# A change to a kernel

A Trainium2 kernel in raw Bass. Each change is traced through the code before it is run; then its result is given, and at the end why.

## The inputs

From the reference program:

~~~python
D_MODEL = 2048
BATCH = 1
SEQ = 256
DEPTH = 1
SB_HEADS = 8
SB_HEAD_DIM = 128
SB_WIDTH = SB_HEADS * SB_HEAD_DIM
Q_BLOCK = 128
S5_WIDTH = 1024
S5_GROUP = 16
S5_GROUPS = S5_WIDTH // S5_GROUP
S5_STATE = 64
ML_HEADS = 4
ML_HEAD_DIM = 256
ML_WIDTH = ML_HEADS * ML_HEAD_DIM
ML_CHUNK = 64
ML_CONV = 4
N_GROUPS = 4
EXPERTS_PER_GROUP = 8
N_EXPERTS = N_GROUPS * EXPERTS_PER_GROUP
TOP_K = 2
EXPERT_FF = 256
EPS = 1e-6
IN_SIZES = (SB_WIDTH, SB_WIDTH, SB_WIDTH,
            S5_WIDTH,
            ML_WIDTH, ML_WIDTH, ML_WIDTH, ML_WIDTH,
            ML_HEADS, ML_HEADS,
            D_MODEL, D_MODEL, D_MODEL)
IN_COLS = sum(IN_SIZES)
HEAD_DIM = 128
BRANCH_WIDTH = D_MODEL // 2
N_BRANCH = 3
PLE_DIM = 256
NORM_EPS = 1e-6
LRU_BLOCK = 64
LRU_BLOCKS = BRANCH_WIDTH // LRU_BLOCK
CONV_WIDTH = 4
LRU_C = 8.0
NSA_HEADS = BRANCH_WIDTH // HEAD_DIM
NSA_KV_HEADS = 2
NSA_GROUP = NSA_HEADS // NSA_KV_HEADS
NSA_KV_WIDTH = NSA_KV_HEADS * HEAD_DIM
CMP_BLOCK = 32
def setup_inputs(seed=0):
    out = dict(first_inputs(seed))
    for name, value in second_inputs(seed + 1).items():
        if name != "x":
            out[name + "_2"] = value
    return out
def setup_inputs(seed=0):
    import zlib
    import numpy as np
    out = dict(_drawn_inputs(seed))
    spreads = {}
    factors = {'norm_mix_g': 8.0,
     'norm_moe_g': 5.444,
     'final_g': 3.04,
     'b_ada': 2.825,
     'ml_conv': 4.292,
     'ml_i_bias': 47.757,
     'ml_f_bias': 3.688,
     's5_lam_re': 64.0,
     's5_lam_im': 63.056,
     's5_log_dt': 64.0,
     's5_b_re': 64.0,
     's5_b_im': 64.0,
     's5_c_re': 64.0,
     's5_c_im': 64.0,
     's5_w_glu': 6.478,
     'moe_b_group': 8.0,
     'moe_b_router': 6.919,
     'ln_gain_2': 3.398,
     'conv_b_2': 2.718,
     'lru_ba_2': 42.013,
     'lru_bx_2': 32.702,
     'cmp_pos_2': 8.0,
     'nsa_q_gain_2': 8.0,
     'nsa_k_gain_2': 8.0,
     'fox_q_gain_2': 8.0,
     'fox_k_gain_2': 8.0,
     'ple_gain_2': 8.0}
    for name, (base, spread) in spreads.items():
        noise = np.random.default_rng([zlib.crc32(name.encode()), seed]).standard_normal(out[name].shape)
        drawn = base * np.exp(spread * noise) if base else spread * noise
        out[name] = jnp.asarray(drawn.astype(out[name].dtype))
    for name, factor in factors.items():
        out[name] = (out[name] * factor).astype(out[name].dtype)
    return out
~~~

## The kernel

This version passes the check below. Parts that the changes do not touch are left out, as marked.

~~~python
import concourse.bass as bass
from concourse import mybir
F32 = mybir.dt.float32
F32R = mybir.dt.float32r
ALU = mybir.AluOpType
ACT = mybir.ActivationFunctionType
AX = mybir.AxisListType.X
ds = bass.ds
P = 128
T = 256
D = 2048
DT = D // P
# ... lines 13 to 15 left out
CH = 16 * P
EPS = 1e-6
MAGIC = 1.5 * 2.0 ** 23
# ... lines 19 to 21 left out
ML_SCALE = 256 ** -0.5
N_EXP, N_GRP, PER_GRP = 32, 4, 8
CAP = 32
N_OVER = 15
TEAM = 4
# ... lines 27 to 33 stand in the diff
RING = 8
RING_ORDER = [2, 3, 0, 1, 6, 7, 4, 5]
N_CMP, CMP_PAD = 15, 16
N_SB = 32
PHASES = [("p_sb", 8), ("g_sb", 8), ("glu", 4), ("g_sb2", 8), ("p_s5", 8), ("g_s5", 16), ("mlif", 1),
          ("ml", 32), ("p_ml", 8), ("g_ml", 16), ("wout", 16), ("router", 1), ("kv", 12), ("bf", 1), ("cmp", 8), ("nsa", 32), ("p_a", 8), ("g_a", 16), ("p_b", 8), ("g_b", 16),
          ("fox", 32), ("p_c", 8), ("g_c", 16), ("wout2", 16), ("ple", 2), ("pgate", 16)]
BASE, NMAIN = {}, 0
for _name, _n in PHASES:
    BASE[_name] = NMAIN
# ... lines 44 to 47 left out
def over(p):
# ... lines 49 to 70 left out
VC, NV = {}, 0
for _name, _n in VECS:
    VC[_name] = NV
# ... lines 74 to 89 left out
def slot(a, i=0, per=1):
    return a % 4, a // 4 + i * per
def build(nc, dr):
    B0 = 16512
    top = [B0]
    def sb(name, shape, dt=F32, at=None):
        size = 4
        for s in shape[1:]:
            size *= s
        size = (size + 31) // 32 * 32
        if at is None:
            at = top[0]
            top[0] += size
        return nc.alloc_sbuf_tensor_at(name, shape, dt, offset=at)
    stage = sb("stage", [P, 4, CH])
# ... lines 105 to 107 left out
    over_lo = sb("over_lo", [P, 2, CH], at=B0 + RING * CH * 4)
# ... lines 109 to 114 left out
    xa = sb("xa", [P, DT, T], at=XH0)
    ident = sb("ident", [P, P])
    ones = sb("ones", [P, P])
    vec = sb("vec", [P, NV])
    mod = sb("mod", [P, 96])
# ... lines 120 to 122 left out
    vtmp = sb("vtmp", [P, 56])
    rinv = sb("rinv", [P, T])
    foxf = sb("foxf", [P, T])
    rms_red = sb("rms_red", [P, T])
# ... lines 127 to 129 left out
    END = nc.sbuf_usable_end
# ... lines 131 to 154 left out
    ar = Area(D0 + 16384, M0)
# ... lines 156 to 160 left out
    ar = Area(M0, S0)
# ... lines 162 to 164 left out
    ar = Area(S0, END)
# ... lines 166 to 170 left out
    ar = Area(S0 + 8192, S0 + 8192 + 6144)
    for n, s in [("y5sg", [P, 2, 2 * T]), ("sg", [P, 2, T])]:
        A[n] = ar("A_" + n, s)
    ar = Area(D0 + 16384, M0)
    B = {}
    for n, s in [("raw", [P, 4, T + 4]), ("cv", [P, 4, T]), ("v", [P, 2, T]), ("so", [P, 2, T]), ("vtok", [P, 2, T])]:
        B[n] = ar("B_" + n, s)
    ar = Area(S0, END)
# ... lines 179 to 182 left out
    ar = Area(D0 + 16384, M0)
    for n in ["li", "lf", "e", "l", "b", "g", "m", "t"]:
        B[n] = ar("B_r" + n, [P, T])
# ... lines 186 to 188 left out
    side_row = [sb(f"side_row{u}", [P, CH], at=at) for u, at in enumerate(side_at)]
    ar = Area(S0, END)
    R = {}
    for n, s in [("bias", [P, 64]), ("L", [P, 2, 64]), ("gmax", [P, 2]), ("eg", [P, 2, 4]), ("gsum", [P, 2]),
                 ("ginv", [P, 2]), ("g4a", [P, 2, 4, 4]), ("g4b", [P, 2, 4, 4]), ("oh", [P, 2, 4]),
# ... lines 194 to 215 stand in the diff
    xt_lo = sb("xt_lo", [P, 2, D], F32R, at=M0)
    xt32 = sb("xt32", [P, 2, D], at=D0 + 16384)
# ... lines 218 to 226 stand in the diff
    over_end2 = sb("over_end2", [P, 2, CH], at=M0)
    ar = Area(D0, M0)
    C = {}
    for n, s, dt in [("kvraw", [P, 12, T], F32), ("kvsq", [P, 4, T], F32), ("xr", [P, 32, 32], F32),
                     ("xrh", [P, 32, 32], F32R), ("xrl", [P, 32, 32], F32R), ("hidc", [P, 4, 32], F32), ("cw2", [P, 4, P], F32),
                     ("pos", [P, 2, 32], F32), ("bf", [P, T], F32)]:
        C[n] = ar("C_" + n, s, dt)
    for i, at in enumerate((S0, S0 + 4096)):
        C[("vrh", "vrl")[i]] = sb("C_" + ("vrh", "vrl")[i], [P, 32, 32], F32R, at=at)
    hid_rows = sb("hid_rows", [32, 2, T], at=S0 + 16384)
    ar = Area(M0, S0)
# ... lines 238 to 240 left out
    ar = Area(S0, END)
# ... lines 242 to 246 left out
    ar = Area(D0 + 16384, M0)
    E = {}
# ... lines 249 to 251 left out
    ar = Area(S0, END)
# ... lines 253 to 256 left out
    ar = Area(S0 + 16384, END)
# ... lines 258 to 260 left out
    acc = nc.alloc_psum_tensor("acc", [P, 4, 512], F32)
    wk = nc.alloc_psum_tensor("wk", [P, 4, 512], F32)
# ... lines 263 to 265 left out
    row_ready = nc.alloc_semaphore("row_ready")
    ada_sum = nc.alloc_semaphore("ada_sum")
# ... lines 268 to 280 left out
    chunk_done = nc.alloc_semaphore("chunk_done")
    sb_done = nc.alloc_semaphore("sb_done")
    sb_evac = nc.alloc_semaphore("sb_evac")
    evac_done = nc.alloc_semaphore("evac_done")
    rms_sq = nc.alloc_semaphore("rms_sq")
    rms_sum = nc.alloc_semaphore("rms_sum")
    rms_var = nc.alloc_semaphore("rms_var")
    rms_sd = nc.alloc_semaphore("rms_sd")
# ... lines 289 to 293 left out
    mod_ready = nc.alloc_semaphore("mod_ready")
# ... lines 295 to 352 left out
    xt_l = nc.alloc_semaphore("xt_l")
    pos_done = nc.alloc_semaphore("pos_done")
    pick_ready = nc.alloc_semaphore("pick_ready")
# ... lines 356 to 362 left out
    over_clear = nc.alloc_semaphore("over_clear")
# ... lines 364 to 378 left out
    rt_d = nc.alloc_semaphore("rt_d")
    rt_a = nc.alloc_semaphore("rt_a")
# ... lines 381 to 416 left out
    def xt_bank(i):
        return (BASE["router"] + 1 + i % 3) % 4
# ... lines 419 to 425 left out
    def _(sp):
# ... lines 427 to 479 left out
    def each(eng, base, n, step, i0=0):
# ... lines 481 to 496 left out
    def _(pool):
        def low(k, q, t=None):
            n = q * 4 + k
            pool.wait_ge(hi_ready, n + 1)
            if not isinstance(n, int) or n >= 2:
                pool.wait_ge(chunk_done, n - 1)
            for part in range(4):
                cs = slice(part * 512, (part + 1) * 512)
                last = pool.tensor_tensor(w_lo[:, k % 2, cs], stage[:, k, cs], w_hi[:, k, cs].bitcast(F32), ALU.subtract)
            last.then_inc(lo_ready, 1)
        pool.wait_ge(sb_done, N_SB)
        pool.wait_ge(rms_lo, 4)
        for k in range(4):
            low(k, 0)
# ... lines 511 to 523 stand in the diff
        pool.memset(over_end2[:], 0.0).then_inc(over_clear, 1)
        each(pool, BASE["kv"], NMAIN - BASE["kv"], low)
    @block.tensor
    def _(pe):
        def mm(o, w, r, start=True, stop=True):
            return pe.matmul(o, w, r, start=start, stop=stop)
        def chunk(k, q, cols, kts, ah, al, mid=None, split=None, merge=None):
# ... lines 531 to 551 left out
            last.then_inc(chunk_done, 1)
# ... lines 553 to 584 left out
        def both(k, q, t=None):
            n = q * 4 + k
            pe.wait_ge(hi_ready, n + 1)
            pe.wait_ge(evac_done, n - 3)
            for t in range(DT):
                pe.matmul(acc[:, k, :], w_hi[:, k, t * P:(t + 1) * P], xhl[:, :, t, :], start=t == 0, stop=False,
                          skip_group_check=True)
            pe.wait_ge(lo_ready, n + 1)
            for t in range(DT):
                last = pe.matmul(acc[:, k, 0:T], w_lo[:, k % 2, t * P:(t + 1) * P], xh[:, t, :], start=False, stop=t == DT - 1,
                                 skip_group_check=True)
            last.then_inc(chunk_done, 1)
        def half(k, q, t=None):
            chunk(k, q, 2, WT, yh, yl)
        def gm(o, w, r, start=False, stop=False):
            return pe.matmul(o, w, r, start=start, stop=stop, skip_group_check=True)
# ... lines 601 to 651 left out
        def side_columns(u):
            v = 2 + u
            pe.wait_ge(row_ready, v + 1)
            for b in range(16):
                last = mm(wk[:, 1, v * 16 + b:v * 16 + b + 1], side_row[u][:, b * P:(b + 1) * P], ones[:, 0:1])
            last.then_inc(ada_sum, 1)
# ... lines 658 to 748 left out
        def stage_b(g, s):
            if s is not None:
# ... lines 751 to 759 left out
                mm(wk[:, 1, :], ones[0:4, :], B["rm"][0:4, :, :]).then_inc(bc_done, 1)
# ... lines 761 to 766 left out
            for j in range(8):
# ... lines 768 to 771 left out
                if j == 1 and s is not None:
# ... lines 773 to 775 left out
                    gm(wk[:, 2, P:T], ones[:], B["stm"][:, T:TRI], stop=True).then_inc(den_done, 1)
# ... lines 777 to 791 left out
        for t in range(16):
            both(*slot(BASE["g_ml"] + t))
            if t == 14:
                side_columns(2)
        for t in range(16):
# ... lines 797 to 821 stand in the diff
                pe.wait_ge(rms_var, 2)
# ... lines 823 to 838 stand in the diff
                n = g * DT + t
                if n >= 2:
                    pe.wait_ge(xg_ready, n - 1)
                if g and t == 1:
                    pe.wait_ge(gT_ready, 3 * g)
                for h in range(2):
                    mm(acc[:, 3 - t % 2, 0:3 * P], xt_hi[:, h, t * P:(t + 1) * P], pick_at[:, h, :], h == 0, False)
                    last = mm(acc[:, 3 - t % 2, 0:3 * P], xt_lo[:, h, t * P:(t + 1) * P], pick_at[:, h, :], False, h == 1)
# ... lines 847 to 888 left out
        def combine(p, i0=0, i1=8):
# ... lines 890 to 893 left out
            for i in range(i0, i1):
# ... lines 895 to 900 left out
                if p == len(TEAMS) - 1 and i >= 3:
                    squares(i - 3)
        def squares(i):
            if not i:
                pe.wait_ge(gains_ready, 1)
            pe.wait_ge(sq_done, 16 + i + 1)
            for t in (2 * i, 2 * i + 1):
                rs = slice(32 * (t % 4), 32 * (t % 4) + 32)
                last = mm(acc[rs, 0, 0:T], R["g2"][:, t, :], sq[:, t, :], t < 4, t >= 12)
# ... lines 910 to 915 stand in the diff
                up_step(0, c - 1)
        pe.wait_ge(xg_ready, DT)
        up_step(0, 3)
        for d in range(TRIPLES):
# ... lines 920 to 1018 left out
        for tt in range(2):
            last = pe.transpose(wk[:, 0, 64 * tt:64 * tt + 24], C["bf"][0:24, tt * P:(tt + 1) * P], ident[0:24, 0:24])
        last.then_inc(c0_p, 1)
        for kv in range(2):
# ... lines 1023 to 1194 left out
        for c in range(2):
# ... lines 1196 to 1200 left out
            for m in range(8):
                o = wk[:, m // 2, (m % 2) * T:(m % 2 + 1) * T]
                for t in range(2):
                    cs = slice((m * 2 + t) * P, (m * 2 + t + 1) * P)
# ... lines 1205 to 1213 left out
    def _(act):
        def fn(o, i, f, **kw):
            return act.activation(o, i, f, **kw)
# ... lines 1217 to 1223 left out
        def step(k, q, evac, more=True):
            act.wait_ge(chunk_done, q * 4 + k + 1)
            evac()
            if more:
                high(k, q + 1)
# ... lines 1229 to 1247 left out
        def side_load(n):
            u, cs = n // 32, slice(n % 2 * (CH // 2), (n % 2 + 1) * (CH // 2))
# ... lines 1250 to 1415 left out
        def stage_b(g, s):
            for j in range(8):
                if s is not None and j == 0:
                    act.wait_ge(dm_arg, s + 1)
                    fn(B["dm"][:], B["dm"][:], ACT.Exp).then_inc(dm_ready, 1)
                    fn(B["emt"][:], wk[:, 1, T:2 * T], ACT.Exp).then_inc(emt_ready, 1)
# ... lines 1422 to 1451 left out
        def scaled_rows(t):
            act.wait_ge(evac_done, BASE["wout"] + t + 1)
            fn(xa[:, t, :], x[:, t, :], ACT.Identity, scale=a2[:, t:t + 1]).then_inc(rms_affine_done, 1)
# ... lines 1455 to 1457 left out
        act.wait_ge(mod_ready, 6)
        for t in range(16):
            wout_step(*slot(BASE["wout"] + t), t, t < 12)
            if t == 12:
                fn(vtmp[:, 12:13], ones[:, 0:1], ACT.Copy).then_inc(hi_ready, 1)
            if t:
# ... lines 1464 to 1488 stand in the diff
                o = acc[:, 3 - t % 2, :].rearrange("p (a c) -> p a c", c=CAP)
                shift = mod[:, 48 + t:49 + t]
                fn(xg[:, :, t, :], o[:, 0:GROUP, :], ACT.Identity, bias=shift)
                fn(xgo[:, :, t, :], o[:, GROUP:GROUP + TEAM, :], ACT.Identity, bias=shift).then_inc(xg_ready, 1)
        def rows_out(p):
            rows = CAP * len(TEAMS[p])
            act.wait_ge(*taken(TEAMS[p][-1], 5))
            if p:
                act.wait_ge(comb_done, 8 * p)
            fn(X["ysb"][0:rows, :], wk[0:rows, :, :].rearrange("p a b -> p (a b)"), ACT.Copy).then_inc(moe_ev, 1)
        over_at = {}
        def over_load(d, c):
            team = TEAMS[triple(d)[2]]
            if (d, c) == (TRIPLES - 1, 5):
                act.wait_ge(*taken(team[-1], 3))
                act.wait_ge(over_clear, 4)
            elif c:
                act.wait_ge(*taken(team[-1], c - 1))
            elif d:
                act.wait_ge(*taken(TEAMS[triple(d - 1)[2]][-1], 5))
# ... lines 1509 to 1518 left out
        act.wait_ge(over_clear, 2)
        over_load(0, 0)
        def silu(p):
            rows = CAP * len(TEAMS[p])
            act.wait_ge(*taken(TEAMS[p][-1], 3))
            if p:
                act.wait_ge(hid_ready, p)
            fn(X["s"][0:rows, :], acc[0:rows, up_bank(p), 0:T], ACT.Silu).then_inc(s_ready, 1)
# ... lines 1527 to 1597 left out
        for kv in range(2):
            for c in range(4):
# ... lines 1600 to 1602 left out
                if c == 3:
                    for ct in range(2):
                        cs = slice(ct * P, (ct + 1) * P)
# ... lines 1606 to 1753 left out
    def _(dve):
        def tt(o, a, b, op):
            return dve.tensor_tensor(o, a, b, op)
        def ts(o, a, s1, op0, s2=None, op1=None):
            return dve.tensor_scalar(o, a, s1, s2, op0, op1) if op1 else dve.tensor_scalar(o, a, s1, None, op0)
        def stt(o, a, s, b, op0, op1):
            return dve.scalar_tensor_tensor(out=o, in0=a, scalar=s, in1=b, op0=op0, op1=op1)
        def cp(o, a):
            return dve.tensor_copy(o, a)
        def red(o, a, op):
            return dve.tensor_reduce(o, a, AX, op)
# ... lines 1765 to 1771 left out
            def next(self):
                self.n += 1
                return self.base + self.n
            def check(self):
                assert self.n == self.per, (self.n, self.per)
        MUL, ADD, SUB, MAX, MIN = ALU.mult, ALU.add, ALU.subtract, ALU.max, ALU.min
# ... lines 1778 to 1802 left out
        done = Count()
# ... lines 1804 to 1817 left out
        ts(s5[:, 8, :], s5[:, 4, :], MAGIC, ADD).then_inc(s5_ready, 1)
        dve.wait_ge(s5_ready, done.next())
        stt(s5[:, 4, :], s5[:, 8, :], -MAGIC, s5[:, 4, :], ADD, SUB).then_inc(s5_ready, 1)
# ... lines 1821 to 1823 left out
        ts(s5[:, 8, :], s5[:, 4, :], 0.25, ADD, MAGIC, ADD).then_inc(s5_ready, 1)
        dve.wait_ge(s5_ready, done.next())
        stt(s5[:, 5, :], s5[:, 8, :], -MAGIC, s5[:, 4, :], ADD, SUB).then_inc(s5_ready, 1)
        dve.wait_ge(s5_ready, done.next())
        ts(s5[:, 5, :], s5[:, 5, :], -0.25, MAX, 0.75, MIN).then_inc(s5b_frac, 1)
# ... lines 1829 to 1842 left out
        dve.reciprocal(s5[:, 11, :], s5[:, 11, :]).then_inc(s5_ready, 1)
# ... lines 1844 to 1854 left out
        tt(s5[:, 0, :], s5[:, 9, :], v("lam_im"), MUL).then_inc(s5_ready, 1)
        dve.wait_ge(s5_ready, done.next())
        tt(s5[:, 13, :], s5[:, 13, :], s5[:, 0, :], SUB).then_inc(s5_ready, 1)
        dve.wait_ge(s5_ready, done.next())
# ... lines 1859 to 1865 stand in the diff
        dve.wait_ge(mod_ready, 1)
        stt(a1[:], mod[:, 16:32], 1.0, vec[:, VC["g_mix"]:VC["g_mix"] + 16], ADD, MUL).then_inc(mod_ready, 1)
        free(0, yl_ready, y5_ready, bu_used, bsc_used)
        split_lo(h32, 0)
        dve.wait_ge(constA_in, 48)
        A_N = 14
        def tables(s):
            b3 = [P, 4, T]
            done = Count(5, s)
            phase = s5[:, 4, ds(s * 4, 4)].unsqueeze(2).to_broadcast(b3)
            tt(A["ph"][:], A["iota"][:].unsqueeze(1).to_broadcast(b3), phase, MUL).then_inc(tab_step, 1)
            dve.wait_ge(tab_step, done.next())
            ts(A["sin"][:], A["ph"][:], MAGIC, ADD).then_inc(tab_step, 1)
            dve.wait_ge(tab_step, done.next())
            stt(A["sin"][:], A["sin"][:], -MAGIC, A["ph"][:], ADD, SUB).then_inc(tab_step, 1)
            dve.wait_ge(tab_step, done.next())
            ts(A["cos"][:], A["ph"][:], 0.25, ADD, MAGIC, ADD).then_inc(tab_step, 1)
            dve.wait_ge(tab_step, done.next())
            stt(A["cos"][:], A["cos"][:], -MAGIC, A["ph"][:], ADD, SUB).then_inc(tab_step, 1)
            dve.wait_ge(tab_step, done.next())
            ts(A["cos"][:], A["cos"][:], -0.25, MAX, 0.75, MIN).then_inc(frac_ready, 1)
        def stage_a(g, s):
# ... lines 1888 to 1893 left out
            stt(A["zm"][:], wk[:, 0, 0:TRI], SB_SCALE, A["mask"][:], MUL, MUL).then_inc(zm_ready, 1)
# ... lines 1895 to 1902 left out
            stt(A["cm"][:, :, 1, :], A["c2"][:, :, 0, :], -1.0, A["c1"][:, :, 1, :], MUL, SUB).then_inc(cm_ready, 1)
# ... lines 1904 to 1972 left out
        def merge_g(g, sg, pt, first=False, t0=0, n=16):
# ... lines 1974 to 2024 left out
        done = Count()
# ... lines 2026 to 2049 left out
        def stage_b(g, s):
            if s is not None:
# ... lines 2052 to 2054 left out
                for st, o, t in ((0, B["dm"][:, 0:T], 0), (1, B["dm"][:, T:TRI], P)):
                    ins = ts(o, wk[:, 1, t:T], B["gcol"][:, ds(s + 4 * st, 1)], ADD, 0.0, MIN)
# ... lines 2057 to 2074 left out
            if s is not None:
# ... lines 2076 to 2081 left out
                tt(B["ad"][:], B["ad"][:], B["emt"][:], MAX).then_inc(vb_ch, 1)
                dve.wait_ge(vb_ch, done.next())
                dve.reciprocal(B["rec"][:], B["ad"][:]).then_inc(vb_ch, 1)
                dve.wait_ge(vb_ch, done.next())
                dve.wait_ge(num_done, s + 1)
                tt(B["y"][:], wk[:, 3, :].rearrange("p (c t) -> p c t", c=2), B["rec"][:].unsqueeze(1).to_broadcast([P, 2, T]), MUL).then_inc(vb_ch, 1)
# ... lines 2088 to 2090 left out
                cp(yh[:, ds(s * 2, 2), :], B["y"][:]).then_inc(vb_ch, 1)
                dve.wait_ge(vb_ch, done.next())
                tt(yl[:, ds(s * 2, 2), :], B["y"][:], yh[:, ds(s * 2, 2), :].bitcast(F32), SUB).then_inc(by_ready, 1)
# ... lines 2094 to 2107 left out
        def add_scaled(k, q, t):
            dve.wait_ge(chunk_done, q * 4 + k + 1)
            stt(x[:, t, :], acc[:, k, 0:T], mod[:, 32 + t:33 + t], x[:, t, :], MUL, ADD).then_inc(evac_done, 1)
        def add_squares(t):
            dve.wait_ge(sq_done, t + 1)
            if t:
                dve.wait_ge(vo_d, t)
                ins = tt(rms_red[:], rms_red[:], wsq[:, t % 2, :], ADD)
            else:
                ins = cp(rms_red[:], wsq[:, 0, :])
            ins.then_inc(vo_d if t < 15 else rms_sq, 1)
        for t in range(16):
            add_scaled(*slot(BASE["wout"] + t), t)
            if t:
                add_squares(t - 1)
            if t == 15:
# ... lines 2124 to 2129 stand in the diff
        dve.reciprocal(rinv[:, 0:2], rinv[:, 0:2]).then_inc(rms_inv, 1)
        dve.wait_ge(rms_inv, 2)
        done = Count()
        L = R["L"]
        dve.wait_ge(chunk_done, BASE["router"] + 1)
        dve.wait_ge(constR_in, 16 * 5)
        cp(R["bias"][:], acc[:, k, 128:192]).then_inc(rt_d, 1)
        dve.wait_ge(rt_d, done.next())
        for h in range(2):
            ins = stt(L[:, h, :], acc[:, k, h * 64:(h + 1) * 64], rinv[:, h:h + 1], R["bias"][:], MUL, ADD)
        ins.then_inc(evac_done, 1)
        dve.wait_ge(evac_done, BASE["router"] + 1)
# ... lines 2142 to 2149 stand in the diff
            tt(a[:], vi, vj, ALU.is_gt).then_inc(rt_d, 1)
            dve.wait_ge(rt_d, done.next())
            tt(b[:], vi, vj, ALU.is_equal).then_inc(rt_d, 1)
            dve.wait_ge(rt_d, done.next())
            for h in range(2):
                ins = tt(b[:, h], b[:, h], tri, MUL)
            ins.then_inc(rt_d, 1)
# ... lines 2157 to 2159 left out
            red(dst[:], a[:], ADD).then_inc(rt_d, 1)
            dve.wait_ge(rt_d, done.next())
        rank(R["oh"], R["g4a"], R["g4b"], Gl, 4, R["tri"][:, 64:80].rearrange("p (j i) -> p j i", j=4))
        ts(R["oh"][:], R["oh"][:], 0.5, ALU.is_lt).then_inc(rt_d, 1)
        dve.wait_ge(rt_d, done.next())
        tt(R["ep"][:], El, R["oh"][:].unsqueeze(3).to_broadcast([P, 2, 4, 8]), MUL).then_inc(rt_d, 1)
        dve.wait_ge(rt_d, done.next())
# ... lines 2167 to 2240 stand in the diff
            for h in range(2):
                for a in range(3):
                    q = TEAM_ORDER[triple(g)[a]]
                    ts(R["pk"][:, h, a * P:(a + 1) * P], R["iota"][:, 0:P], R["off"][:, 0, h, q:q + 1],
                       ALU.is_equal).then_inc(pick_half, 1)
            for h in range(2):
                for a in range(3):
                    q = TEAM_ORDER[triple(g)[a]]
                    dve.wait_ge(pick_half, 6 * g + 3 * h + a + 1)
                    ins = stt(pick_at[:, h, a * P:(a + 1) * P], R["iota"][:, 0:P], R["off"][:, 1, h, q:q + 1],
                              R["pk"][:, h, a * P:(a + 1) * P], ALU.is_equal, ADD)
            ins.then_inc(pick_ready, 1)
        def weigh(p):
            q = TEAM_ORDER[p]
            for w, to_ in ((0, R["pg"]), (1, R["pk2"])):
                for h in range(2):
                    ts(to_[:, h, :], R["iota"][:, 0:P], R["off"][:, w, h, q:q + 1], ALU.is_equal,
                       R["gw"][:, w, h:h + 1], MUL).then_inc(pg_half, 1)
            dve.wait_ge(pg_half, 4 * p + 4)
            tt(R["pg"][:], R["pg"][:], R["pk2"][:], ADD).then_inc(pg_ready, 1)
        def collect(p):
            dve.wait_ge(comb_used, 8 * p)
            for i in range(8):
                dve.wait_ge(comb_done, 8 * p + i + 1)
                for j in range(2):
                    t = 2 * i + j
                    ins = stt(x[:, t, :], wk[:, i % 4, j * T:(j + 1) * T], mod[:, 80 + t:81 + t], x[:, t, :], MUL, ADD)
                if p == len(TEAMS) - 1 and i >= 4:
# ... lines 2269 to 2281 stand in the diff
        ts(eidx[:], R["eid"][:], 1.0 / CAP, MUL).then_inc(slots_ready, 1)
        g_fin = vec[:, VC["g_fin"]:VC["g_fin"] + 16]
        dve.memset(R["g2"][:, :, 0:16], 1.0)
        g_row = g_fin.unsqueeze(2).to_broadcast([P, 16, 16])
        tt(R["g2"][:, :, 16:32], g_row, g_row, MUL)
        for j in range(2):
            red(R["row"][:, j:j + 1], ident[:, 16 * j:P:32], ADD)
# ... lines 2289 to 2295 stand in the diff
            if p:
                dve.wait_ge(turn_done, p)
            tt(X["hid"][0:rows, :], X["s"][0:rows, :], acc[0:rows, up_bank(p), T:2 * T], MUL).then_inc(hid_ready, 1)
        def turned(p):
            rows = CAP * len(TEAMS[p])
            dve.wait_ge(turn_done, p + 1)
            if p:
                dve.wait_ge(*taken(TEAMS[p - 1][-1], 5))
            if p > 1:
                dve.wait_ge(comb_done, 8 * (p - 1))
            cp(X["hT"][:, :, 0:rows], acc[:, 2, 0:T].rearrange("p (a b) -> p a b", a=2)[:, :, 0:rows]).then_inc(hT_ready, 1)
            cp(X["gT"][0:rows, p % 2, :], acc[0:rows, 2, T:2 * T]).then_inc(gT_ready, 1)
# ... lines 2308 to 2333 left out
        dve.wait_ge(comb_used, 8 * (len(TEAMS) - 1) + 4)
        dve.wait_ge(ot_used, 16)
        dve.wait_ge(rms_sum, 4)
# ... lines 2337 to 2343 left out
        def scaled(g):
            for t in range(4 * g, 4 * g + 4):
                ins = stt(hb[:, t, :], x[:, t, :], R["gg"][:, t:t + 1], rms_red[:], MUL, MUL)
# ... lines 2347 to 2361 left out
        done = Count()
# ... lines 2363 to 2431 left out
        def stage_c(g, s):
# ... lines 2433 to 2451 left out
            for i in range(2):
                for tt_ in range(2):
                    ins = stt(C["z"][:, i, below(tt_)], wk[:, i, below(tt_)], C["rq"][:, tt_:tt_ + 1],
# ... lines 2455 to 2458 left out
            for tt_ in range(2):
                ins = stt(C["zc"][:, tt_, :], wk[:, 3, T + 16 * tt_:T + 16 * tt_ + 16], C["rq"][:, tt_:tt_ + 1], C["mcmp"][:, tt_, :], MUL, ADD)
# ... lines 2461 to 2490 left out
            for j in range(4):
                z = C["z"][:, j // 2, below(j % 2)]
                ins = ts(z, z, C["sm"][:, 2 + j:3 + j], MUL)
            ins.then_inc(c_d, 1)
            done.next()
            for j in range(2):
                ins = ts(C["zc"][:, j, :], C["zc"][:, j, :], C["sm"][:, j:j + 1], MUL)
# ... lines 2498 to 2532 left out
        done = Count()
# ... lines 2534 to 2545 left out
        def stage_d(g, s):
# ... lines 2547 to 2572 left out
            for j in range(2):
                ins = stt(E["z"][:, below(j)], wk[:, 0, below(j)], E["rq"][:, j:j + 1], E["cb"][:, below(j)], MUL, ADD)
# ... lines 2575 to 2593 left out
            for j in range(2):
                ins = ts(E["z"][:, below(j)], E["z"][:, below(j)], E["sm"][:, j:j + 1], MUL)
# ... lines 2596 to 2645 left out
def _layout(i):
# ... lines 2647 to 2661 left out
    a["sb"] = _tiles(interleave(w, [(0, P), (1024, P), (2048, P), (3072, P)], 8), DT)
# ... lines 2663 to 2692 left out
    for kv in range(2):
        at = BASE["cmp"] + 4 * kv
# ... lines 2695 to 2700 left out
    vec = np.zeros((P, NV), f)
# ... lines 2702 to 2751 left out
    key = (np.arange(2)[None, :] * P + r[:, None])[:, :, None]
    tok = np.arange(T)[None, None, :]
    a["ident"] = np.eye(P, dtype=f)
    a["ones"] = np.ones((P, P), f)
    a["tri"] = (r[:, None] >= r[None, :]).astype(f)
    a["iota"] = np.tile(np.arange(T, dtype=f), (P, 1))
    later = lambda m: np.ascontiguousarray(np.concatenate([m[:, 0, :], m[:, 1, P:]], -1).astype(f))
    a["mask_strict"] = later(key < tok)
    a["mask_incl"] = later(key <= tok)
# ... lines 2761 to 2767 stand in the diff
    a["tri_small"] = np.tile(np.concatenate([lower(8), lower(4)]), (P, 1))
    return a
def kernel(**inputs):
    import numpy as np
    import concourse.bacc as bacc
    from concourse.bass_utils import run_bass_kernel_spmd as run
    arrays = _layout({k: np.asarray(v) for k, v in inputs.items()})
# ... lines 2775 to 2781 left out
~~~

## The check

Each version is built for the chip and then run in the instruction-level simulator with its race detector on. The run must end, and the outputs must be finite and agree with the reference within bounds. A version can fail by a data race, a semaphore race, a deadlock, NaN or inf, wrong values, a read of memory that it has not written, or a refusal by the build. The simulator fills memory that was never written with NaN and refuses most reads of bytes that still belong to an earlier tile.

## Change 1, to the kernel above

~~~diff
--- before.py
+++ after.py
@@ -27,7 +27,7 @@
 TILES = N_EXP + N_OVER
 GROUP = 2 * TEAM
 TRIPLES = N_EXP // GROUP
-PICK_AT = 27
+EG_AT, PICK_AT, EX_AT = 2, 17, 19
 TEAM_ORDER = [0, 1, 8, 2, 3, 9, 4, 5, 10, 6, 11, 7]
 TEAMS = [tuple(t for t in range(TEAM * q, TEAM * q + TEAM) if t < TILES) for q in TEAM_ORDER]
 assert len(TEAMS) == 3 * TRIPLES
@@ -194,22 +194,20 @@
                  ("ep", [P, 2, 4, 8]), ("es", [P, 2, 8]), ("e8a", [P, 2, 8, 8]), ("e8b", [P, 2, 8, 8]),
                  ("sel", [P, 2, 8]), ("emax", [P, 2]), ("ex", [P, 2, 8]), ("esum", [P, 2]), ("einv", [P, 2]),
                  ("wi", [P, 2, 8]), ("gates", [P, 2, 4, 8]), ("tri", [P, 80]), ("wsq", [P, 2, T]),
-                 ("pick", [P, 2, 4, 8]), ("cnt", [P, 32]), ("over", [P, 32]), ("first", [P, 32]), ("incl", [P, 32]),
-                 ("slot", [P, 2, 32]), ("far", [P, 2, 32]), ("is1", [P, 2, 32]), ("s1", [P, 2]), ("s2", [P, 2]),
+                 ("pick", [P, 2, 4, 8]), ("cnt", [P, 32]), ("before", [P, 32]), ("upto", [P, 32]), ("erel", [P, 32]),
+                 ("slot", [P, 2, 32]), ("far", [P, 2, 32]), ("is1", [P, 2, 32]), ("s12", [P, 2, 2]), ("ssum", [P, 2]),
                  ("gw", [P, 2, 2]), ("off", [P, 2, 2, len(TEAMS)]), ("iota", [P, T]), ("ltri", [P, P]), ("erow", [P, 32]),
-                 ("gofs", [P, len(TEAMS)]), ("xe", [P, N_OVER, 32]), ("xf", [P, N_OVER, 32]), ("eid", [P, N_OVER]),
+                 ("gofs", [P, len(TEAMS)]), ("pick_at", [P, 2, 3 * P]), ("eid", [P, N_OVER]),
                  ("pk", [P, 2, 3 * P]), ("gg", [P, 16]), ("row", [P, 2])]:
         if n == "wsq":
             WSQ = ar.at
-        if n == "xe":
-            XE = ar.at
-        R[n] = ar("R_" + n, s)
+        R[n] = ar("R_" + n, s, F32R if n == "pick_at" else F32)
+    pick_at = R["pick_at"]
     eidx = ar("R_eidx", [P, N_OVER], mybir.dt.int32)
     live = ar("R_live", [P, N_OVER], mybir.dt.int32)
     wsq = R["wsq"]
     R["pk2"] = sb("R_pk2", [P, 2, P], at=WSQ)
     R["pg"] = sb("R_pg", [P, 2, P], at=WSQ + 1024)
-    R["g2"] = sb("R_g2", [P, 16, 32], at=XE)
     xgo = ar("xgo", [P, TEAM, DT, CAP])
     assert ar.at <= END
     xt_hi = sb("xt_hi", [P, 2, D], F32R, at=D0)
@@ -218,9 +216,13 @@
     ar = Area(D0 + 16384, M0)
     X = {}
     for n, s, dt in [("ysb", [P, D], F32), ("s", [P, T], F32), ("hid", [P, T], F32), ("hT", [P, 2, P], F32), ("gT", [P, 2, T], F32),
-                     ("pick_at", [P, 2, 3 * P], F32R)]:
+                     ("xe", [P, N_OVER, 32], F32)]:
+        if n == "xe":
+            XE = ar.at
         X[n] = ar("X_" + n, s, dt)
-    pick_at = X["pick_at"]
+    R["xe"] = X["xe"]
+    R["xf"] = sb("R_xf", [P, N_OVER, 32], at=WSQ)
+    R["g2"] = sb("R_g2", [P, 16, 32], at=XE)
     xg = sb("xg", [P, GROUP, DT, CAP], at=XH0)
     over_hi = sb("over_hi", [P, 2, CH], at=XH0 + 2 * CH * 4)
     over_end1 = sb("over_end1", [P, 2, CH], at=D0)
@@ -511,13 +513,17 @@
         each(pool, 4, BASE["router"] - 4, low)
         pool.wait_ge(hi_ready, BASE["router"] + 1)
         pool.memset(vtmp[:, 11:12], 0.0).then_inc(lo_ready, 1)
+        pool.wait_ge(chunk_done, BASE["router"])
+        pool.memset(over_lo[:], 0.0).then_inc(over_clear, 1)
         for i in range(8):
-            cs = slice(i % 4 * 512, (i % 4 + 1) * 512)
+            h, cs = i % 2, slice(i // 2 * 512, (i // 2 + 1) * 512)
+            if i == 0:
+                pool.wait_ge(rt_d, PICK_AT)
+            if i == 2:
+                pool.wait_ge(pick_ready, 1)
             pool.wait_ge(xt_h, i + 1)
-            pool.tensor_tensor(xt_lo[:, i // 4, cs], xt32[:, i // 4, cs], xt_hi[:, i // 4, cs].bitcast(F32),
-                               ALU.subtract).then_inc(xt_l, 1)
-        pool.wait_ge(chunk_done, BASE["kv"])
-        pool.memset(over_lo[:], 0.0).then_inc(over_clear, 1)
+            pool.tensor_tensor(xt_lo[:, h, cs], xt32[:, h, cs], xt_hi[:, h, cs].bitcast(F32), ALU.subtract).then_inc(xt_l, 1)
+        pool.wait_ge(ada_sum, 7)
         pool.memset(over_hi[:], 0.0).then_inc(over_clear, 1)
         pool.wait_ge(xg_done, DT * TRIPLES)
         pool.memset(over_end1[:], 0.0).then_inc(over_clear, 1)
@@ -797,25 +803,25 @@
             deep(*slot(BASE["wout"] + t), merge=0 if t == 0 else None)
         k, q = slot(BASE["router"])
         pe.wait_ge(load[k], (q + ADA_TURNS + SB_TURNS) * 16 + 16)
-        pe.wait_ge(evac_done, BASE["router"] - 3)
+        pe.wait_ge(evac_done, BASE["router"] - 2)
+        pe.wait_ge(mod_ready, 4)
         for t in range(DT):
+            last = mm(acc[0:64, xt_bank(0), 0:1], stage[:, k, t * P:t * P + 64], mod[:, 48 + t:49 + t], t == 0, t == DT - 1)
+        last.then_inc(ada_sum, 1)
+        for t in range(DT):
+            if t == 11:
+                pe.wait_ge(evac_done, BASE["router"])
+                pe.wait_ge(rms_sq, 2)
+                for h in range(2):
+                    last = mm(acc[:, xt_bank(2), h:h + 1], rms_red[:, h * P:(h + 1) * P], ones[:, 0:1])
+                last.then_inc(rms_sum, 1)
             pe.wait_ge(rms_affine_done, 16 + t + 1)
             for h in range(2):
-                last = gm(acc[:, k, h * 64:(h + 1) * 64], xa[:, t, h * P:(h + 1) * P], stage[:, k, t * P:t * P + 64], t + h == 0)
-        pe.wait_ge(evac_done, BASE["router"])
-        pe.wait_ge(rms_sq, 2)
-        for h in range(2):
-            last = mm(acc[:, xt_bank(2), h:h + 1], rms_red[:, h * P:(h + 1) * P], ones[:, 0:1])
-        last.then_inc(rms_sum, 1)
-        pe.wait_ge(mod_ready, 4)
-        for t in range(DT):
-            gm(acc[:, k, 128:192], mod[:, 48 + t:49 + t].to_broadcast([P, P]), stage[:, k, t * P:t * P + 64])
-        gm(acc[:, k, 128:192], vec[0:64, VC["b_rt"]:VC["b_rt"] + 1].to_broadcast([64, P]), ident[0:64, 0:64],
-           stop=True).then_inc(chunk_done, 1)
-        for i in range(8):
-            h, q4 = i // 4, i % 4
-            if i == 3:
-                side_columns(3)
+                gm(acc[:, k, h * 64:(h + 1) * 64], xa[:, t, h * P:(h + 1) * P], stage[:, k, t * P:t * P + 64], t + h == 0)
+        pe.wait_ge(mod_ready, 7)
+        gm(acc[:, k, 128:192], vtmp[0:64, 13:14].to_broadcast([64, P]), ident[0:64, 0:64], stop=True).then_inc(chunk_done, 1)
+        def turned_rows(i):
+            h, q4 = i % 2, i // 2
             if i >= 3:
                 pe.wait_ge(xt_h, i - 2)
             if i == 2:
@@ -823,16 +829,22 @@
             for j in range(4):
                 last = pe.transpose(acc[:, xt_bank(i), j * P:(j + 1) * P], xa[:, 4 * q4 + j, h * P:(h + 1) * P], ident[:])
             last.then_inc(xt_done, 1)
-        pe.wait_ge(mod_ready, 7)
+        for i in range(6):
+            turned_rows(i)
+        pe.wait_ge(row_ready, 6)
         pe.wait_ge(rt_d, PICK_AT)
         pe.wait_ge(constR_in, 16 * 5)
-        mm(wk[:, 1, 0:32], R["ltri"][:], R["pick"][:, 0, :, :])
-        mm(wk[:, 1, 32:64], R["ltri"][:], R["pick"][:, 1, :, :], True, False)
-        mm(wk[:, 1, 32:64], ones[:], R["pick"][:, 0, :, :], False, True)
-        mm(wk[:, 1, 64:96], ones[:], R["pick"][:, 0, :, :], True, False)
-        mm(wk[:, 1, 64:96], ones[:], R["pick"][:, 1, :, :], False, True).then_inc(pos_done, 1)
+        mm(wk[:, 2, 0:32], R["ltri"][:], R["pick"][:, 0, :, :])
+        mm(wk[:, 2, 32:64], R["ltri"][:], R["pick"][:, 1, :, :], True, False)
+        mm(wk[:, 2, 32:64], ones[:], R["pick"][:, 0, :, :], False, True)
+        mm(wk[:, 2, 64:96], ones[:], R["pick"][:, 0, :, :], True, False)
+        mm(wk[:, 2, 64:96], ones[:], R["pick"][:, 1, :, :], False, True).then_inc(pos_done, 1)
+        for i in range(6, 8):
+            turned_rows(i)
+        side_columns(3)
+        for _ in range(30):
+            mm(acc[:, k, T:T + P], ones[:], ident[:])
         pe.wait_ge(xt_h, 8)
-        pe.wait_ge(xt_l, 8)
         def gather(g, tiles):
             pe.wait_ge(pick_ready, g + 1)
             for t in tiles:
@@ -910,6 +922,7 @@
             if i == 7:
                 last.then_inc(rms_sum, 1)
         for c in range(4):
+            pe.wait_ge(xt_l, 2 * c + 2)
             gather(0, range(4 * c, 4 * c + 4))
             if c:
                 pe.wait_ge(xg_ready, 4 * c)
@@ -1464,25 +1477,22 @@
                 scaled_rows(t - 1)
             if t == 15:
                 scaled_rows(t)
+                act.wait_ge(rms_var, 2)
+                fn(rinv[:, 0:2], rinv[:, 0:2], ACT.Sqrt).then_inc(rms_sd, 1)
             if t == 2:
                 for name, src in [("tri", "tri_small"), ("ltri", "tri_below"), ("erow", "expert_row"), ("gofs", "group_row"),
                                   ("iota", "iota")]:
                     act.dma_start(R[name][:], dr[src]).then_inc(constR_in, 16)
             side_next("wout", t)
-        act.wait_ge(rms_var, 2)
-        fn(rinv[:, 0:2], rinv[:, 0:2], ACT.Sqrt).then_inc(rms_sd, 1)
         act.wait_ge(rms_inv, 2)
         for i in range(8):
             act.wait_ge(xt_done, i + 1)
-            h, cs = i // 4, slice(i % 4 * 512, (i % 4 + 1) * 512)
+            h, cs = i % 2, slice(i // 2 * 512, (i // 2 + 1) * 512)
             fn(xt32[:, h, cs], acc[:, xt_bank(i), :], ACT.Identity, scale=rinv[:, h:h + 1])
             fn(xt_hi[:, h, cs], acc[:, xt_bank(i), :], ACT.Identity, scale=rinv[:, h:h + 1]).then_inc(xt_h, 1)
-            if i == 2:
-                act.wait_ge(rt_d, 3)
-                fn(R["eg"][:], R["eg"][:], ACT.Exp).then_inc(rt_a, 1)
-            if i == 3:
-                act.wait_ge(rt_d, 19)
-                fn(R["ex"][:], R["ex"][:], ACT.Exp).then_inc(rt_a, 1)
+        act.wait_ge(rt_d, EX_AT)
+        fn(R["eg"][:], R["eg"][:], ACT.Exp)
+        fn(R["ex"][:], R["ex"][:], ACT.Exp).then_inc(rt_a, 1)
         def rows_in(g, tiles):
             for t in tiles:
                 act.wait_ge(xg_done, g * DT + t + 1)
@@ -1859,7 +1869,7 @@
         tt(s5[:, 13, :], s5[:, 13, :], s5[:, 11, :], MUL).then_inc(s5_ready, 1)
         dve.wait_ge(s5_ready, done.next())
         def modulation(v, n=1):
-            dve.wait_ge(ada_sum, v + n)
+            dve.wait_ge(ada_sum, v + n + (v == 5))
             cs = slice(16 * v, 16 * (v + n))
             tt(mod[:, cs], wk[:, 1, cs], vec[:, VC["b_ada"] + 16 * v:VC["b_ada"] + 16 * (v + n)], ADD).then_inc(mod_ready, 1)
         modulation(0, 2)
@@ -2124,6 +2134,8 @@
                 add_squares(t)
             side_sum("wout", t)
         k, q = slot(BASE["router"])
+        dve.wait_ge(ada_sum, 6)
+        tt(vtmp[0:64, 13:14], acc[0:64, xt_bank(0), 0:1], vec[0:64, VC["b_rt"]:VC["b_rt"] + 1], ADD).then_inc(mod_ready, 1)
         dve.wait_ge(rms_sum, 2)
         ts(rinv[:, 0:2], acc[:, xt_bank(2), 0:2], 1.0 / D, MUL, EPS, ADD).then_inc(rms_var, 1)
         dve.wait_ge(rms_sd, 2)
@@ -2142,8 +2154,7 @@
         Gl, El = L[:, :, 0:4], L[:, :, 32:64].rearrange("p a (g e) -> p a g e", g=4)
         red(R["gmax"][:], Gl, MAX).then_inc(rt_d, 1)
         dve.wait_ge(rt_d, done.next())
-        tt(R["eg"][:], Gl, R["gmax"][:].unsqueeze(2).to_broadcast([P, 2, 4]), SUB).then_inc(rt_d, 1)
-        dve.wait_ge(rt_d, done.next())
+        assert done.n == EG_AT, done.n
         def rank(dst, a, b, v, n, tri):
             s4 = [P, 2, n, n]
             vi, vj = v.unsqueeze(2).to_broadcast(s4), v.unsqueeze(3).to_broadcast(s4)
@@ -2167,74 +2178,41 @@
         red(R["es"][:], R["ep"][:].rearrange("p a g e -> p a e g"), ADD).then_inc(rt_d, 1)
         dve.wait_ge(rt_d, done.next())
         rank(R["sel"], R["e8a"], R["e8b"], R["es"][:], 8, R["tri"][:, 0:64].rearrange("p (j i) -> p j i", j=8))
-        ts(R["sel"][:], R["sel"][:], 1.5, ALU.is_lt).then_inc(rt_d, 1)
-        dve.wait_ge(rt_d, done.next())
-        red(R["emax"][:], R["es"][:], MAX).then_inc(rt_d, 1)
-        dve.wait_ge(rt_d, done.next())
-        tt(R["ex"][:], R["es"][:], R["emax"][:].unsqueeze(2).to_broadcast([P, 2, 8]), SUB).then_inc(rt_d, 1)
-        dve.wait_ge(rt_d, done.next())
-        assert done.n == 19, done.n
-        dve.wait_ge(rt_a, 2)
-        tt(R["ex"][:], R["ex"][:], R["sel"][:], MUL).then_inc(rt_d, 1)
-        dve.wait_ge(rt_d, done.next())
-        red(R["esum"][:], R["ex"][:], ADD).then_inc(rt_d, 1)
-        dve.wait_ge(rt_d, done.next())
-        red(R["gsum"][:], R["eg"][:], ADD).then_inc(rt_d, 1)
-        dve.wait_ge(rt_d, done.next())
-        tt(R["esum"][:], R["esum"][:], R["gsum"][:], MUL).then_inc(rt_d, 1)
-        dve.wait_ge(rt_d, done.next())
-        dve.reciprocal(R["einv"][:], R["esum"][:]).then_inc(rt_d, 1)
-        dve.wait_ge(rt_d, done.next())
-        tt(R["wi"][:], R["ex"][:], R["einv"][:].unsqueeze(2).to_broadcast([P, 2, 8]), MUL).then_inc(rt_d, 1)
-        dve.wait_ge(rt_d, done.next())
-        for h in range(2):
-            ins = tt(R["gates"][:, h], R["oh"][:, h].unsqueeze(2).to_broadcast([P, 4, 8]),
-                     R["wi"][:, h].unsqueeze(1).to_broadcast([P, 4, 8]), MUL)
-        ins.then_inc(rt_d, 1)
-        dve.wait_ge(rt_d, done.next())
-        assert done.n == 26, done.n
+        def step(ins):
+            ins.then_inc(rt_d, 1)
+            dve.wait_ge(rt_d, done.next())
+        step(ts(R["sel"][:], R["sel"][:], 1.5, ALU.is_lt))
         for h in range(2):
             ins = tt(R["pick"][:, h], R["oh"][:, h].unsqueeze(2).to_broadcast([P, 4, 8]),
                      R["sel"][:, h].unsqueeze(1).to_broadcast([P, 4, 8]), MUL)
-        ins.then_inc(rt_d, 1)
-        dve.wait_ge(rt_d, done.next())
+        step(ins)
         assert done.n == PICK_AT, done.n
-        modulation(5)
-        dve.wait_ge(pos_done, 1)
-        def step(ins):
-            ins.then_inc(rt_d, 1)
-            dve.wait_ge(rt_d, done.next())
+        red(R["emax"][:], R["es"][:], MAX)
+        step(tt(R["eg"][:], Gl, R["gmax"][:].unsqueeze(2).to_broadcast([P, 2, 4]), SUB))
+        step(tt(R["ex"][:], R["es"][:], R["emax"][:].unsqueeze(2).to_broadcast([P, 2, 8]), SUB))
+        assert done.n == EX_AT, done.n
         pick = R["pick"][:].rearrange("p a g e -> p a (g e)")
         gates = R["gates"][:].rearrange("p a g e -> p a (g e)")
         both = lambda a: a.unsqueeze(1).to_broadcast([P, 2, 32])
-        pos = wk[:, 1, 0:64].rearrange("p (a e) -> p a e", a=2)
-        step(cp(R["cnt"][:], wk[:, 1, 64:96]))
-        step(ts(R["over"][:], R["cnt"][:], CAP + 0.5, ALU.is_gt))
-        for j in range(2, T // CAP):
-            step(stt(R["over"][:], R["cnt"][:], CAP * j + 0.5, R["over"][:], ALU.is_gt, ADD))
-        step(dve.tensor_tensor_scan(R["incl"][:], ones[:, 0:1].to_broadcast([P, 32]), R["over"][:], 0.0, MUL, ADD))
-        step(tt(R["first"][:], R["incl"][:], R["over"][:], SUB))
-        step(stt(R["cnt"][:], R["first"][:], float(CAP), R["erow"][:], MUL, SUB))
-        step(ts(R["cnt"][:], R["cnt"][:], float(CAP * (N_EXP - 1)), ADD))
-        step(ts(R["far"][:], pos, CAP - 0.5, ALU.is_gt))
-        step(tt(R["far"][:], R["far"][:], both(R["cnt"][:]), MUL))
-        step(tt(R["slot"][:], pos, both(R["erow"][:]), ADD))
+        pos = wk[:, 2, 0:64].rearrange("p (a e) -> p a e", a=2)
+        step(ts(R["erel"][:], R["erow"][:], -float(CAP * (N_EXP - 1)), ADD))
+        dve.wait_ge(pos_done, 1)
+        tt(R["slot"][:], pos, both(R["erow"][:]), ADD)
+        step(ts(R["before"][:], wk[:, 2, 64:96], -(CAP + 1) / 2, ADD, 1.0 / CAP, MUL))
+        step(ts(R["before"][:], R["before"][:], MAGIC, ADD))
+        step(ts(R["before"][:], R["before"][:], -MAGIC, ADD, 0.0, MAX))
+        step(dve.tensor_tensor_scan(R["upto"][:], ones[:, 0:1].to_broadcast([P, 32]), R["before"][:], 0.0, MUL, ADD))
+        step(tt(R["before"][:], R["upto"][:], R["before"][:], SUB))
+        step(stt(R["cnt"][:], R["before"][:], float(CAP), R["erel"][:], MUL, SUB))
+        step(stt(R["far"][:], pos, CAP - 0.5, both(R["cnt"][:]), ALU.is_gt, MUL))
         step(tt(R["slot"][:], R["slot"][:], R["far"][:], ADD))
         step(stt(R["slot"][:], R["slot"][:], 1.0, pick, ADD, MUL))
-        step(ts(R["slot"][:], R["slot"][:], -1.0, ADD))
-        step(red(R["s1"][:], R["slot"][:], MAX))
-        step(tt(R["is1"][:], R["slot"][:], R["s1"][:].unsqueeze(2).to_broadcast([P, 2, 32]), ALU.is_equal))
-        step(tt(R["far"][:], R["is1"][:], gates, MUL))
-        step(red(R["gw"][:, 0, :], R["far"][:], ADD))
-        step(tt(R["is1"][:], pick, R["is1"][:], SUB))
-        step(tt(R["far"][:], R["is1"][:], gates, MUL))
-        step(red(R["gw"][:, 1, :], R["far"][:], ADD))
-        step(tt(R["far"][:], R["is1"][:], R["slot"][:], MUL))
-        step(red(R["s2"][:], R["far"][:], ADD))
-        for w in range(2):
-            sw = R["s1"] if w == 0 else R["s2"]
-            for h in range(2):
-                step(stt(R["off"][:, w, h, :], R["gofs"][:], -1.0, sw[:, h:h + 1].to_broadcast([P, len(TEAMS)]), MUL, ADD))
+        red(R["s12"][:, 0, :], R["slot"][:], MAX)
+        step(red(R["ssum"][:], R["slot"][:], ADD))
+        step(tt(R["s12"][:, 1, :], R["ssum"][:], R["s12"][:, 0, :], SUB))
+        b12 = [P, 4, len(TEAMS)]
+        step(tt(R["off"][:].rearrange("p w h q -> p (w h) q"), R["s12"][:].rearrange("p w h -> p (w h)").unsqueeze(2).to_broadcast(b12),
+                R["gofs"][:].unsqueeze(1).to_broadcast(b12), SUB))
         def pick_rows(g):
             if g:
                 dve.wait_ge(xg_done, DT * g)
@@ -2269,13 +2247,31 @@
                     ins.then_inc(ot_used, 4)
                 else:
                     ins.then_inc(comb_used, 1)
+        pick_rows(0)
+        dve.wait_ge(rt_a, 1)
+        tt(R["ex"][:], R["ex"][:], R["sel"][:], MUL)
+        step(red(R["gsum"][:], R["eg"][:], ADD))
+        step(red(R["esum"][:], R["ex"][:], ADD))
+        step(tt(R["esum"][:], R["esum"][:], R["gsum"][:], MUL))
+        step(dve.reciprocal(R["einv"][:], R["esum"][:]))
+        step(tt(R["wi"][:], R["ex"][:], R["einv"][:].unsqueeze(2).to_broadcast([P, 2, 8]), MUL))
+        for h in range(2):
+            ins = tt(R["gates"][:, h], R["oh"][:, h].unsqueeze(2).to_broadcast([P, 4, 8]),
+                     R["wi"][:, h].unsqueeze(1).to_broadcast([P, 4, 8]), MUL)
+        step(ins)
+        step(tt(R["is1"][:], R["slot"][:], R["s12"][:, 0, :].unsqueeze(2).to_broadcast([P, 2, 32]), ALU.is_equal))
+        step(tt(R["far"][:], R["is1"][:], gates, MUL))
+        step(red(R["gw"][:, 0, :], R["far"][:], ADD))
+        step(tt(R["is1"][:], pick, R["is1"][:], SUB))
+        step(tt(R["far"][:], R["is1"][:], gates, MUL))
+        step(red(R["gw"][:, 1, :], R["far"][:], ADD))
+        modulation(5)
         dve.wait_ge(xt_l, 8)
-        pick_rows(0)
         b7 = [P, N_OVER, 32]
         over_row = R["iota"][:, 0:N_OVER].unsqueeze(2).to_broadcast(b7)
-        step(tt(R["xe"][:], R["first"][:].unsqueeze(1).to_broadcast(b7), over_row, ALU.is_le))
-        step(ts(live[:], R["iota"][:, 0:N_OVER], R["incl"][:, 31:32], ALU.is_lt))
-        step(tt(R["xf"][:], R["incl"][:].unsqueeze(1).to_broadcast(b7), over_row, ALU.is_gt))
+        step(tt(R["xe"][:], R["before"][:].unsqueeze(1).to_broadcast(b7), over_row, ALU.is_le))
+        step(ts(live[:], R["iota"][:, 0:N_OVER], R["upto"][:, 31:32], ALU.is_lt))
+        step(tt(R["xf"][:], R["upto"][:].unsqueeze(1).to_broadcast(b7), over_row, ALU.is_gt))
         step(tt(R["xe"][:], R["xe"][:], R["xf"][:], MUL))
         step(tt(R["xe"][:], R["xe"][:], R["erow"][:].unsqueeze(1).to_broadcast(b7), MUL))
         step(red(R["eid"][:], R["xe"][:], ADD))
@@ -2289,7 +2285,7 @@
         tt(R["gg"][:], g_fin, vec[:, VC["g_ln2"]:VC["g_ln2"] + 16], MUL).then_inc(gains_ready, 1)
         pick_rows(1)
         weigh(0)
-        dve.wait_ge(mod_ready, 7)
+        dve.wait_ge(mod_ready, 8)
         def hidden(p):
             rows = CAP * len(TEAMS[p])
             dve.wait_ge(s_ready, p + 1)
@@ -2761,7 +2757,7 @@
     a["mask_neg"] = np.where(tok <= key, 0, NEG).astype(f)
     a["tri_below"] = (r[:, None] < r[None, :]).astype(f)
     a["expert_row"] = np.tile(CAP * np.arange(N_EXP, dtype=f), (P, 1))
-    a["group_row"] = np.tile(TEAM * CAP * np.arange(len(TEAMS), dtype=f), (P, 1))
+    a["group_row"] = np.tile(1 + TEAM * CAP * np.arange(len(TEAMS), dtype=f), (P, 1))
     blk = np.arange(16)[None, None, :]
     a["mask_cmp"] = np.where((blk < N_CMP) & (16 * blk + 31 <= key), 0, NEG).astype(f)
     lower = lambda n: (np.arange(n)[None, :] < np.arange(n)[:, None]).astype(f).ravel()
~~~

### Trace

1. Hunks in order.
   - Constants: `EG_AT, PICK_AT, EX_AT = 2, 17, 19`.
   - R area: `pick_at` moves in, `xe`/`xf` move out, `s1`/`s2` become `s12`/`ssum`.
   - X area: `xe` takes the old place of `pick_at`. `xf` aliases `wsq`, and `g2` sits at the new XE.
   - Pool: `over_lo` is cleared at chunk_done 125. The `xt_lo` order becomes h = i%2. There are new waits on rt_d, pick_ready and ada_sum 7.
   - PE: the router bias goes first as a column in bank xt_bank(0), and the rms sums sit at t == 11. Turned rows are split 6+2, positions go to wk bank 2, `side_columns(3)` comes later, and 30 filler matmuls are added. The gather waits xt_l per c.
   - ACT: Sqrt is earlier, the row order changes, both Exps come last with one rt_a.
   - DVE: `modulation(5)` waits 7. A bias add is new, the slot arithmetic is shorter, the gates come after `pick_rows(0)`, and mod_ready becomes 8.
   - Host: `group_row` gains 1.

2. Banks. BASE["router"] = 8+8+4+8+8+16+1+32+8+16+16 = 125, so k = 1. xt_bank(0), (1), (2) are 2, 3, 0. Chunks 121..124 use banks 1, 2, 3, 0. The new wait `evac_done, BASE["router"] - 2` is 123, so chunks up to 122 are evacuated. Banks 1 and 2 are free, which are exactly those the bias column and the logits write. Bank 0 is written at t == 11 after evac_done 125. This closes.

3. Does the bias column survive, and is its bank reused too soon? PE writes `acc[0:64, 2, 0:1]` and raises ada_sum. DVE waits `ada_sum, 6`, adds b_rt and raises mod_ready. PE waits mod_ready 7 before the last gm, and `turned_rows(0)` writes bank 2 only after that. The operands are one PSUM input, one SBUF input and an SBUF output, all starting at partition 0, which is legal. The last gm writes columns 128:192 with start False. The first gm of bank 1 cleared the bank's written-bits and no matmul since has touched those columns, so it overwrites, as the Trainium skill's PSUM page describes. The value is vtmp[e] on each token row, equal to the old sum.

4. Counts. ada_sum is 2 after v = 0,1, and 5 after `side_columns(2)`. The bias makes 6 and `side_columns(3)` makes 7. `modulation(5)` waits 5+1+1 = 7. mod_ready reaches 6 before wout (`act.wait_ge(mod_ready, 6)`), the bias makes 7 and modulation(5) makes 8, matching the DVE wait of 8. Each sum comes from one engine in order, so no wait can be met by the wrong increment.

5. Can the moved Sqrt deadlock? ACT at t = 15 has issued scaled_rows(0..15), then waits rms_var 2. DVE needs ada_sum 6 and rms_sum 2. PE reaches t == 11 with rms_affine_done at 27, already issued. The remaining question is whether `side_sum("wout", 15)` needs a load from `side_next("wout", 15)`, now behind the wait. Both bodies are left out, so that link is unresolved. Nothing printed requires it.

6. Turned rows. i = 0..7 gives banks 2, 3, 0, 2, 3, 0, 2, 3. For i >= 3 the wait xt_h i-2 frees the row three back. i = 2 waits rms_var 2, after DVE read bank 0. ACT stores with h = i%2 and columns i//2*512, matching `xa[:, 4 * q4 + j, h * P:...]`. Gather c needs both halves of q4 = c, Pool steps 2c and 2c+1, and waits xt_l 2c+2: 2, 4, 6, 8. This is exact.

7. Cycle through Pool? Pool i = 2 waits pick_ready 1. That needs pos_done, which needs six turned rows (xt_h 3) and rt_d 17. None of these waits on Pool's subtractions. DVE waits xt_l 8 only after `pick_rows(0)`. There is no cycle.

8. rt_d. Bias copy 1, gmax 2 (= EG_AT). A rank took five steps in the old count (3 to 8), so now 7. Then oh 8, ep 9, es 10, rank 15, sel 16, pick 17, eg 18, ex 19. The asserts hold. `red(R["emax"])` has no increment, but the eg step follows it on the FIFO VectorE queue and its completion is awaited before ex reads emax. The same pattern covers `slot` before its reuse, `s12[:, 0, :]` before the subtraction, and `ex*sel` before esum. ACT does eg then ex, and rt_a 1 on the later covers both.

9. Arithmetic. Old over = ceil(cnt/32)-1, floored at 0. New is round((cnt-16.5)/32), floored at 0. cnt 0 gives -0.516, then -1, then 0. cnt 32 gives 0.484, then 0. cnt 33 gives 0.516, then 1. cnt 64 gives 1. cnt 65 gives 1.516, then 2. cnt 256 gives 7.48, then 7. No ties occur. `cnt` = 32*before - erow + 992, as before. Slots are now s+1 for picks and 0 elsewhere. The max is s1+1, sum minus max is s2+1, and gofs carries the extra 1, so off = s - 128q. `off` is laid out w, h, q and `s12` w, h, so both flattenings agree. `is1` cannot match a zero slot because the max is at least 1.

10. PSUM wk. Positions use bank 2 and `side_columns(3)` uses bank 1 while DVE reads bank 2: different banks. Could PE overwrite bank 1 before modulation(5) reads it? The down projection of `hidden` data needs hT_ready, and DVE produces that only after `dve.wait_ge(mod_ready, 8)`. The filler matmuls write acc bank 1 columns 256:384 after rt_d 17, when DVE has finished reading that bank. Nobody reads them.

11. SBUF aliases. X: ysb 8192 + s 1024 + hid 1024 + hT 1024 + gT 2048 = 13312, so xe spans 13312..15232 and g2 ends at 15360. Both lie inside the 16384 bytes of xt32. DVE writes xe after `xt_l, 8`, when Pool has read all of xt32. xf (1920 bytes) fits wsq (2048), whose last reader was DVE's add_squares, and pk2/pg are written later by the same queue after awaited steps. g2 follows the awaited reduction of xe. In R, offsets before `pick_at` keep their sizes after 32-byte rounding, and 3072 replaces 3840, so the area shrinks.

12. Does g2 at its new place meet an early load? C's cw2 starts at D0+29184 and overlaps g2 at D0+29696, which PE reads in the last combine. The code that fills cw2 is left out, so this stays open.

13. Early clears. `over_lo` is at B0+65536, past the eight ring slots. The w_lo halves appear to lie there, read last by chunk 124, and chunk_done 125 covers that. `over_hi` at XH0+16384 is past xa and waits ada_sum 7, after `side_columns(3)`. The place of side_row[3] is not printed. The wait protects it if it lies in over_hi. over_clear still reaches 2 and then 4.

14. Weighing. Every printed count, bank and value agrees. The riskiest access is DVE's xe write over xt32, closed by `dve.wait_ge(xt_l, 8)`. Next is the reuse of bank 2 after the bias column, closed by `pe.wait_ge(mod_ready, 7)`. The unprinted side loads, side_row[3] and cw2 leave some doubt of a race or a hang. The forecast is a pass.

Verdict before the run: it passes the check (chance of passing: 82 in 100).

### Result

The version passed the check.

## Why change 1 passed

A near version failed with a data race:

~~~text
RaceCondition: Single-core race (core 0)
WRITE(over_hi_208) without proper synchronization with prior op READ(side_row3_147) which is PE instruction #6325, but this WRITE is only synchronized with PE instructions through #6324.
Prior Instruction I-6023 :  PE Matmult wait:S[row_ready]>=6 out=[dt.float32@wk_set+592:[[2048, 128], [1, 1]]] in=[dt.float32@ones_59_set:[[128, 128], [1, 1]], dt.float32@side_row3_147_set:[[2048, 128], [1, 128]]] start_tensor_calc=True stop_tensor_calc=True tile_size=(128, 128) tile_position=(0, 0) 
Current Instruction I-1016 :  PL Memset out=[dt.float32@over_hi_208_set:[[4096, 128], [1, 4096]]] mode=Const constant=0  update:S[over_clear]++1
~~~

From that version to this one:

~~~diff
--- before.py
+++ after.py
@@ -514,4 +514,6 @@
         pool.wait_ge(hi_ready, BASE["router"] + 1)
         pool.memset(vtmp[:, 11:12], 0.0).then_inc(lo_ready, 1)
+        pool.wait_ge(chunk_done, BASE["router"])
+        pool.memset(over_lo[:], 0.0).then_inc(over_clear, 1)
         for i in range(8):
             h, cs = i % 2, slice(i // 2 * 512, (i // 2 + 1) * 512)
@@ -522,6 +524,5 @@
             pool.wait_ge(xt_h, i + 1)
             pool.tensor_tensor(xt_lo[:, h, cs], xt32[:, h, cs], xt_hi[:, h, cs].bitcast(F32), ALU.subtract).then_inc(xt_l, 1)
-        pool.wait_ge(chunk_done, BASE["kv"])
-        pool.memset(over_lo[:], 0.0).then_inc(over_clear, 1)
+        pool.wait_ge(ada_sum, 7)
         pool.memset(over_hi[:], 0.0).then_inc(over_clear, 1)
         pool.wait_ge(xg_done, DT * TRIPLES)
~~~

The tightest place is Pool's clear of `over_hi`, whose bytes hold `side_row[3]` (the overlap is known from the message, since the side row addresses are not printed). `side_columns(3)` reads that row on PE. `pool.wait_ge(ada_sum, 7)` keeps the clear behind it: five sums through `side_columns(2)`, the router bias column makes six, and the last matmul of `side_columns(3)` makes seven.

The near version waited only `chunk_done, BASE["kv"]`, that is 126. The router chunk reaches that count before the turned rows. Pool's `xt_h` wait, 8 on the last trip, also follows `xt_done` 8. In the new order that is raised just before `side_columns(3)`. So Pool was ordered through #6324, likely the last transpose, and not with #6325. The message's output `wk_set+592` is 512 + 80, column v = 5, b = 0, the first matmul of `side_columns(3)`.

Before the change, `side_columns(3)` ran at `i == 3`, ahead of later transposes. The wait on `xt_h` 8 then covered it, because matmuls complete in program order (the Trainium skill's TensorE page). Moving the block removed that cover. The deciding rule is the message's: a write needs a synchronised path from the earlier read.

On a chip. No chip run of this version is shown, and a pass in the simulator leaves that open.

The trace in hindsight. The forecast was right. Step 13 decided it: it named the clear of `over_hi`, the wait on ada_sum 7 and `side_row[3]`, though only as "if it lies in over_hi", and step 14 ranked the `xe` write as riskier. Steps 5, 12 and 13 rested on left-out lines (`side_sum`, `side_next`, the fill of `cw2`, the side row addresses). The run settles these in the simulator: no hang from the earlier Sqrt and no race at `g2`. The near version's message settles that `side_row[3]` does share bytes with `over_hi`.

To carry over. When a block of reads on one engine moves after the signals that a later overwrite waits on, recheck which increment now follows the last read. Wait on that block's own increment, recounting it if the change adds another increment to the same semaphore.
